# A change to a kernel

A Trainium2 kernel in raw Bass. Each change is traced through the code before it is run; then its result is given, and at the end why.

## The inputs

From the reference program:

~~~python
D_MODEL = 1024
BATCH = 1
SEQ = 1024
DEPTH = 1
CHUNK = 64
N_LEFT_CHUNKS = 8
BAND_CHUNKS = N_LEFT_CHUNKS + 1
BAND = BAND_CHUNKS * CHUNK
LEFT_PAD = N_LEFT_CHUNKS * CHUNK
MIX_WIDTH = D_MODEL
CONV_WIDTH = MIX_WIDTH // 2
ATTN_WIDTH = MIX_WIDTH - CONV_WIDTH
HEAD_DIM = 64
N_HEADS = ATTN_WIDTH // HEAD_DIM
CONV_GROUPS = 8
CONV_K = 3
REL_CLIP = 128
D_FF = -(-8 * D_MODEL // (3 * 256)) * 256
PROJ_WIDTH = 3 * CONV_WIDTH + 3 * ATTN_WIDTH
EPS = 1e-6
NEG_INF = -1e30
kernel_name = "hybrid_shortconv_chunkattn_sandwich_trunk"
_drawn_inputs = setup_inputs
def setup_inputs(seed: int = 0) -> dict:
    key = jax.random.key(seed)
    ks = jax.random.split(key, 14)
    f32 = jnp.float32
    def gain(k, n):
        return 1.0 + 0.1 * jax.random.normal(k, (DEPTH, n), f32)
    return {
        "x": jax.random.normal(ks[0], (BATCH, SEQ, D_MODEL), f32),
        "w_in": jax.random.normal(ks[1], (DEPTH, D_MODEL, PROJ_WIDTH), f32) * D_MODEL ** -0.5,
        "w_conv": jax.random.normal(ks[2], (DEPTH, CONV_WIDTH, CONV_K), f32) * CONV_K ** -0.5,
        "rel_bias": 0.5 * jax.random.normal(ks[3], (DEPTH, N_HEADS, 2 * REL_CLIP + 1), f32),
        "g_conv_out": gain(ks[4], CONV_WIDTH),
        "g_attn_out": gain(ks[5], ATTN_WIDTH),
        "w_out": jax.random.normal(ks[6], (DEPTH, MIX_WIDTH, D_MODEL), f32) * MIX_WIDTH ** -0.5,
        "g_pre_mix": gain(ks[7], D_MODEL),
        "g_post_mix": gain(ks[8], D_MODEL),
        "g_pre_ffn": gain(ks[9], D_MODEL),
        "g_post_ffn": gain(ks[10], D_MODEL),
        "w_ffn_in": jax.random.normal(ks[11], (DEPTH, D_MODEL, 2 * D_FF), f32) * D_MODEL ** -0.5,
        "w_ffn_out": jax.random.normal(ks[12], (DEPTH, D_FF, D_MODEL), f32) * D_FF ** -0.5,
    }
def setup_inputs(seed=0):
    import zlib
    import numpy as np
    out = dict(_drawn_inputs(seed))
    spreads = {}
    factors = {}
    for name, (base, spread) in spreads.items():
        noise = np.random.default_rng([zlib.crc32(name.encode()), seed]).standard_normal(out[name].shape)
        drawn = base * np.exp(spread * noise) if base else spread * noise
        out[name] = __import__('jax').numpy.asarray(drawn.astype(out[name].dtype))
    for name, factor in factors.items():
        out[name] = (out[name] * factor).astype(out[name].dtype)
    return out
~~~

## The kernel

This version passes the check below. Parts that the changes do not touch are left out, as marked.

~~~python
from contextlib import ExitStack, contextmanager
import concourse.bass as bass
from concourse import mybir
F32 = mybir.dt.float32
F32R = mybir.dt.float32r
I32 = mybir.dt.int32
ALU = mybir.AluOpType
ACT = mybir.ActivationFunctionType
P = 128
EPS = 1e-6
NEG = -1e30
class Chain:
    def __init__(self, engine, sem):
        self.engine, self.sem, self.count, self.base = engine, sem, 0, 0
    def __call__(self, instruction):
        instruction.then_inc(self.sem, 1)
        self.count += 1
        self.engine.wait_ge(self.sem, self.base + self.count)
    @contextmanager
    def loop(self, i, rounds, per_round):
        before = self.count
        self.base = i * per_round
        yield
        assert self.count - before == per_round, (self.count - before, per_round)
        self.base = 0
        self.count = before + rounds * per_round
def trunk_layer(nc, x, w_in, w_conv, rel_bias, g_conv_out, g_attn_out, w_out, g_pre_mix, g_post_mix,
                g_pre_ffn, g_post_ffn, w_ffn_in, w_ffn_out, out):
    _, SEQ, D = x.shape
    _, CONV, TAPS = w_conv.shape
    _, HEADS, REL = rel_bias.shape
    ATTN = g_attn_out.shape[1]
    FF = w_ffn_out.shape[1]
    HD = ATTN // HEADS
    CLIP = (REL - 1) // 2
    CHUNK = 64
    LEFT = 8 * CHUNK
    NT = SEQ // P
    KT = D // P
    PAIRS = HEADS // 2
    UNITS = 2 * NT
    BAND = LEFT + P
    STEPS = NT + 1
    HALF = SEQ // 2
    NF = FF // P
    assert CONV // P == PAIRS and NT == 8 and KT == 8 and HD == 64 and D == SEQ == 1024 and NF == 22
    FIRST = 2
    OUT0 = FIRST + 5 * (PAIRS - 1) + 3
    PASSES = [(0, 1, 2), (3, 4, 5), (6, 7)]
    ROWS = [0, 1, 2, 4, 5, 6, 7, 3] + [3, 7, 6, 5, 0, 1, 2, 4] + [4, 2, 1, 0, 3, 7, 6, 5]
    LOAD = list(range(8)) + [7, 6, 5, 4] + list(range(8, 12)) + [11, 10, 9, 8] + list(range(12, 16))
    AGAIN = 8
    FIN0 = OUT0 + max(LOAD) + 1
    NOUT = len(PASSES) * KT
    OPS = 7
    PLAIN = 2
    ROUNDS = NF - PLAIN
    OP0 = FIN0 + 2 * PLAIN
    W0 = OP0 + OPS * ROUNDS
    RAW0 = FIN0 // 2 + PLAIN
    NP = NF // 2
    CHUNKS = OPS * NP
    RING = 6
    SLOTS = 12
    LEAD = 9
    BY_TILE = 8
    x_d, out_d = x[0], out[0]
    win_d = w_in[0].rearrange("(k p) n -> p k n", p=P)
    wout_d = w_out[0]
    fin_d = w_ffn_in[0].rearrange("(k p) n -> p k n", p=P)
    fout_d = w_ffn_out[0]
    x2_d = nc.dram_tensor("x2_scratch", [SEQ, D], F32, kind="Internal").ap()
    a_d = nc.dram_tensor("act_scratch", [CHUNKS * P, 512], F32, kind="Internal").ap()
    t_d = nc.dram_tensor("weight_scratch", [4 * NP * P, 512], F32, kind="Internal").ap()
    ERW = BAND + P - 1
    ext_d = nc.dram_tensor("bias_scratch", [HEADS, ERW], F32, kind="Internal").ap()
    ctx = ExitStack()
    with ctx:
        def sb(name, shape, dt=F32):
            return ctx.enter_context(nc.sbuf_tensor(name, shape, dt))
        def sem(name):
            return ctx.enter_context(nc.semaphore(name))
        hT = sb("hT", [P, 2, KT, SEQ], F32R)
        with nc.sbuf_tensor("ws_plain", [P, 4, 2, D], F32) as ws_plain:
            pass
        ws = sb("ws", [P, 4, 2, D], F32R)
        raw = sb("raw", [P, 2, D])
        with nc.sbuf_tensor("arena", [P, NF * SEQ], F32) as arena:
            pass
        arena_r = sb("arena_r", [P, NF * SEQ], F32R)
        misc = sb("misc", [P, 4 * BAND])
        ident = sb("ident", [P, P])
        group = sb("group", [P, 2])
        params = sb("params", [P, PAIRS, 5])
        cur = sb("cur", [P, 5])
        nmax = sb("nmax", [P, 4])
        lsum = sb("lsum", [P, UNITS])
        osq = sb("osq", [P, UNITS])
        omax = sb("omax", [P, 1])
        o_raw = sb("o_raw", [P, NT, P])
        o_eps = sb("o_eps", [P, UNITS])
        ssq = sb("ssq", [P, 32])
        var = sb("var", [P, 16])
        rst = sb("rst", [P, 16])
        newt = sb("newt", [P, 16])
        mhalf = sb("mhalf", [P, 16])
        var_pool = sb("var_pool", [P, 1])
        xrs = sb("xrs", [P, NT])
        yrs = sb("yrs", [P, NT])
        x2rs = sb("x2rs", [P, NT])
        crs = sb("crs", [P, 16])
        gate = sb("gate", [P, 1])
        sq_junk = sb("sq_junk", [P, HD])
        psum = ctx.enter_context(nc.psum_tensor("psum", [P, 4 * 1024], F32))
        PP = [psum[:, n * 1024:(n + 1) * 1024] for n in range(4)]
        def row(n, width=SEQ, at=0):
            return arena[:, n * SEQ + at:n * SEQ + at + width]
        yT = 0
        BIAS = 8
        QN, KN = 13, 14
        V_ROWS = (18, 3, 15, 7)
        CV, CU, CR = 19, 20, 21
        cu = row(CU, SEQ + TAPS - 1)
        q_parts, k_parts = [[ws[:, slot, part, :] for part in range(2)] for slot in (2, 3)]
        bias = arena[:, BIAS * SEQ:BIAS * SEQ + HEADS * BAND]
        s_sb = [misc[:, n * BAND:(n + 1) * BAND] for n in range(2)] + [row(n, BAND) for n in (16, 17)]
        pT = [misc[:, (2 + n) * BAND:(3 + n) * BAND] for n in range(2)]
        turned = misc[:, :].rearrange("p (h b) -> p h b", b=BAND)
        ext = row(CR, ERW)[0:HEADS, :]
        relb = row(CU, REL)[0:HEADS, :]
        o_turned = row(16, 2 * P, BAND)
        JUNK = CV
        GPRE = 15
        g_rows, g_columns = row(12)[0:KT, 0:P], row(12, KT, P)
        def row_r(n):
            return arena_r[:, n * SEQ:(n + 1) * SEQ]
        first_w = [(row_r(13), row_r(14)), (row_r(16), row_r(17))]
        v_raw = [raw[:, 0, :], raw[:, 1, :], misc[:, 0:SEQ], misc[:, SEQ:2 * SEQ]]
        def v_weights(part, k):
            return ws[:, k // 2, part, k % 2 * 512:(k % 2 + 1) * 512]
        def v_tile(i, at=0, width=512):
            return row(V_ROWS[i // 2], width, i % 2 * 512 + at)
        def v_bank(i):
            return PP[3][:, (i + 1) % 2 * HALF:((i + 1) % 2 + 1) * HALF]
        YS, XS, ODD = (16, 19, 12), (13, 14, 17, 18), 21
        EVEN = [row(20), row(15), row(20), o_raw[:, :, :].rearrange("p i c -> p (i c)")]
        GPM, GPF = [misc[:, n * SEQ:(n + 1) * SEQ] for n in range(2)]
        junk_out = misc[:, 2 * SEQ:2 * SEQ + 512].bitcast(mybir.dt.bfloat16)
        T34, T12 = 0, 8
        even_h, odd_h = [[hT[:, part, :, :].rearrange("p k (m e s) -> p k m e s", e=2, s=P)[:, :, :, e, :]
                          for part in range(2)] for e in range(2)]
        t34 = [arena_r[:, T34 * SEQ:(T34 + KT) * SEQ].rearrange("p (k m a s) -> p k m a s", k=KT, a=2, s=P)[:, :, :, part, :]
               for part in range(2)]
        t12 = arena_r[:, T12 * SEQ:(T12 + 8) * SEQ].rearrange("p (b a k c) -> p b a k c", b=2, a=2, k=KT)
        def b_operand(i, part, k):
            if i == 0:
                return even_h[part][:, k]
            if i == 1:
# ... lines 159 to 165 left out
            if i == 5:
                return t34[part][:, 4 + k]
            return odd_h[part][:, 4 + k]
        def w_op(i):
            both = ws[:, ffn_slot(i // 2), i % 2, :]
            return both[:, 0:512], both[:, 512:1024]
        def out_op(c, part):
            slot = c % SLOTS
            if slot < 4:
                return w_op(2 * slot + part)
            both = hT[:, part, slot - 4, :]
            return both[:, 0:512], both[:, 512:1024]
        u2, u3, c22, s11, s4 = [misc[:, n * 512:(n + 1) * 512] for n in range(5)]
        s1, s2 = [o_raw[:, 4 * n:4 * n + 4, :].rearrange("p i c -> p (i c)") for n in range(2)]
        a11, a12, a21, a22 = [raw[:, gu, at:at + 512] for gu in range(2) for at in (0, 512)]
        s3 = a21
        w_raw = (a11, s2, s3, a12, s1, a22, s4)
        BANK = [psum[:, n * 512:(n + 1) * 512] for n in range(4)]
        def blocks(ap):
            return ap.rearrange("p (m s) -> p m s", s=P)
        sil = [misc[:, n * SEQ:(n + 1) * SEQ] for n in range(2)]
        ACT0, ACT1, SUMS, WOUT = 16, 17, 18, 20
        act11, act21, act12, act22 = [row(n, 512, at) for n in (ACT0, ACT1) for at in (0, 512)]
        as1, as2, as4, t4 = [row(n, 512, at) for n in (SUMS, SUMS + 1) for at in (0, 512)]
        as3 = act21
        wb11, wb12, wb21, wb22 = [row(n, 512, at) for n in (WOUT, WOUT + 1) for at in (0, 512)]
        t1 = wb12
        t2, t3 = [ws_plain[:, 3, 1, at:at + 512] for at in (0, 512)]
        raw_ring = [raw[:, 0, :], raw[:, 1, :], o_raw[:, :, :].rearrange("p i c -> p (i c)"), row(0), row(1), row(2)]
        EVEN_ROWS, ODD_ROWS, X2_ROWS, GPOST = 3, 7, 11, 19
        def a_block(p, i):
            return a_d[(p * NP + i) * P:(p * NP + i + 1) * P, :]
        def t_block(p, i):
            return t_d[((p - 1) * NP + i) * P:((p - 1) * NP + i + 1) * P, :]
        def out_bank(p, n):
            at = (p + 1) % 2 * 2048 + n * 512
            return psum[:, at:at + 512]
        def banks_for_h(n):
            if n < NT:
                return n % 3 * 1024, 512
            return {0: (2048, 512), 1: (2048, 512), 2: (2048, 512), 3: (0, 512), 4: (1024, 512),
                    5: (512, 1024), 6: (2560, 1024), 7: (512, 1024)}[n - NT]
        def h_psum(n, half):
            at, step = banks_for_h(n)
            return psum[:, at + half * step:at + half * step + 512]
        def h_parts(part, n):
            at, step = banks_for_h(n)
            to = hT[:, part, :, n % NT * P:(n % NT + 1) * P]
            if step == 512:
                return [(psum[:, at:at + 1024].rearrange("p (k s) -> p k s", s=P), to)]
            return [(h_psum(n, half).rearrange("p (k s) -> p k s", s=P), to[:, 4 * half:4 * half + 4, :])
                    for half in range(2)]
        def weights_ahead(c):
            if c < KT - 1:
                return (c + 1,)
            return (c + 3,) if 1 <= c % KT <= 4 and c >= KT else ()
        def ffn_slot(g):
            return (0, 2, 1, 3)[g % 4]
        def out_slot(c):
            return ((0, 2, 1, 3), (3, 1, 2, 0), (0, 2, 1, 3))[c // KT][c % 4]
        def first_a(c):
            both = ws[:, 3, c, :]
            return both[:, 0:3 * P], both[:, 512:512 + 3 * P]
        def a_at(c, tile):
            if c < 2:
                return [part[:, tile * P:(tile + 1) * P] for part in first_a(c)]
            return [hT[:, part, ROWS[c], tile * P:(tile + 1) * P] for part in range(2)]
        x_landed = [sem(f"x_landed{n}") for n in range(NT)]
        gpre_landed = sem("gpre_landed")
        g_turned = sem("g_turned")
        g_columns_made = sem("g_columns_made")
        g_spread = sem("g_spread")
        gpre_made = sem("gpre_made")
        h0_ready = sem("h0_ready")
        h0_psum = sem("h0_psum")
        h0_hi = sem("h0_hi")
        const_landed = sem("const_landed")
        rel_landed = sem("rel_landed")
        ext_stored = sem("ext_stored")
# ... lines 245 to 251 stand in the diff
        w_split = sem("w_split")
        chunk_used = sem("chunk_used")
        x_sq = sem("x_sq")
        x_rs = sem("x_rs")
        h_ready = sem("h_ready")
        hT_psum = sem("hT_psum")
        hT_hi = sem("hT_hi")
        hT_done = sem("hT_done")
        proj_free = sem("proj_free")
        v_landed = [sem(f"v_landed{n}") for n in range(4)]
        v_hi = sem("v_hi")
        v_split = sem("v_split")
        v_psum = sem("v_psum")
        v_copied = sem("v_copied")
        half_used = sem("half_used")
        half_free = [sem(f"half_free{n}") for n in range(2)]
        qk_high = sem("qk_high")
        qk_ready = sem("qk_ready")
        scores_psum = sem("scores_psum")
        biased = sem("biased")
        exp_done = sem("exp_done")
        pT_psum = sem("pT_psum")
        pT_act = sem("pT_act")
        pT_dve = sem("pT_dve")
        o_psum = sem("o_psum")
        o_copied = sem("o_copied")
        o_back = sem("o_back")
        o_sq = sem("o_sq")
        o_ready = sem("o_ready")
        tile_free = sem("tile_free")
        conv_sq = sem("conv_sq")
        conv_factors = sem("conv_factors")
        conv_rs = sem("conv_rs")
        conv_stat = sem("conv_stat")
        conv_var = sem("conv_var")
        o_var = sem("o_var")
        o_rs = sem("o_rs")
        y_rs = sem("y_rs")
        x2_rs = sem("x2_rs")
        pool_seq = sem("pool_seq")
        conv_norm = sem("conv_norm")
        conv_mixed = sem("conv_mixed")
        oT_psum = sem("oT_psum")
        oT_read = sem("oT_read")
        e_copied = sem("e_copied")
        t_first = sem("t_first")
        t_made = sem("t_made")
        t_hi = sem("t_hi")
        t_lo = sem("t_lo")
        s_made = sem("s_made")
        prod = sem("prod")
        p1_copied = sem("p1_copied")
        u2_made = sem("u2_made")
        u3_made = sem("u3_made")
        c22_made = sem("c22_made")
        c21_made = sem("c21_made")
        c12_made = sem("c12_made")
        sil1_done = sem("sil1_done")
        sil2_done = sem("sil2_done")
        acts_stored = sem("acts_stored")
        sa_made = sem("sa_made")
        s_stored = sem("s_stored")
        s3_stored = sem("s3_stored")
        ta_made = sem("ta_made")
        t_stored = sem("t_stored")
        wo_landed = sem("wo_landed")
        chunk_landed = [sem(f"chunk_landed{n}") for n in range(RING)]
        out_hi = sem("out_hi")
        out_split = sem("out_split")
        out_done = sem("out_done")
        first_copied = sem("first_copied")
        sums_ready = sem("sums_ready")
        root_ready = sem("root_ready")
        root_table = sem("root_table")
        sum2_made = sem("sum2_made")
        sum3_made = sem("sum3_made")
        q21_made = sem("q21_made")
        q22_made = sem("q22_made")
        q11_made = sem("q11_made")
# ... lines 331 to 359 left out
        def scores_at(u):
            if keys(u)[1] == BAND:
# ... lines 362 to 380 left out
        def pT_of(t, i):
            if i % 2 == 0:
                return turned[:, 2:4, :]
            if t < 2:
                return arena[:, 5 * SEQ:7 * SEQ].rearrange("p (h b) -> p h b", h=2)[:, :, 0:BAND]
            return bias[:, 0:2 * BAND].rearrange("p (h b) -> p h b", h=2)
# ... lines 387 to 397 left out
        def _(sp):
# ... lines 399 to 403 left out
            def col(w, at):
                return w[:, :, bass.ds(at, P)]
# ... lines 406 to 409 left out
            for n in range(NT):
# ... lines 411 to 414 left out
                if n == 5:
                    sp.wait_ge(v_split, 1)
                    load(0, win_d[:, :, o_q:o_q + P])
            sp.wait_ge(v_split, 2)
# ... lines 419 to 430 left out
                if g == OUT0 + 4:
                    sp.wait_ge(o_psum, PAIRS * NT)
                    sp.dma_start(GPM, g_post_mix[0].partition_broadcast(P)).then_inc(gmix_landed, 16)
                if g == OUT0 + 6:
                    sp.dma_start(GPF, g_pre_ffn[0].partition_broadcast(P)).then_inc(gmix_landed, 16)
                if OUT0 + 4 <= g < OUT0 + 8:
                    load_x(g - OUT0 - 4)
                if g - OUT0 in X_AFTER:
                    i = X_AFTER[g - OUT0]
                    sp.wait_ge(h_ready, NT + i - 3)
                    sp.wait_ge(x2_stored[i % 4], 16)
                    load_x(i)
            for j in range(PLAIN + 1):
                for gu in range(2):
                    free(j * 2 + FIN0 + gu)
                    load(gu, col(fin_d, j * P + gu * FF))
            with sp.Fori(1, ROUNDS) as n:
                for gu in range(2):
                    sp.wait_ge(w_split, n * OPS + OP0 - OPS + (4, 6)[gu])
                    load(gu, col(fin_d, n * P + PLAIN * P + gu * FF))
            for c in range(CHUNKS):
                p, i = c // NP, c % NP
                to = raw_ring[c % RING]
                if c < 3:
                    sp.wait_ge(w_split, W0 - 1)
                elif c < RING:
                    sp.wait_ge(prod, OPS * (ROUNDS - 1) + 3)
                else:
                    sp.wait_ge(out_split, 2 * (c - RING) + 2)
                if p == 0:
                    sp.wait_ge(acts_stored, 48 * (i + 1))
                if c == NP:
                    sp.wait_ge(s_stored, 48 * NP)
                    sp.wait_ge(s3_stored, 16 * NP)
                    sp.wait_ge(t_stored, 64 * NP)
                sp.dma_start(to[:, 0:512], a_block(p, i)).then_inc(chunk_landed[c % RING], 16)
                if 1 <= p <= 4:
                    b = t_block(p, i)
                else:
                    f, at = {0: (2 * i, 0), 5: (2 * i + 1, 0), 6: (2 * i + 1, 512)}[p]
                    b = fout_d[f * P:(f + 1) * P, at:at + 512]
                sp.dma_start(to[:, 512:1024], b).then_inc(chunk_landed[c % RING], 16)
            for n in range(4):
                src = row(EVEN_ROWS + n)
                if n < 3:
                    sp.wait_ge(out_ready, 6 + 2 * n)
                    sp.dma_start(out_d[2 * n * P:(2 * n + 1) * P, :], src).then_inc(last_stored, 16)
                    continue
                for half in (1, 0):
                    sp.wait_ge(out_ready, 12 - half)
                    sp.dma_start(out_d[2 * n * P:(2 * n + 1) * P, half * HALF:(half + 1) * HALF],
                                 src[:, half * HALF:(half + 1) * HALF]).then_inc(last_stored, 16)
            sp.wait_ge(last_stored, 80)
        @block.gpsimd
        def _(pool):
            nc.gpsimd.memset(ident[:, :], 0.0).then_inc(consts_made, 1)
            pool.wait_ge(consts_made, 1)
            nc.gpsimd.affine_select(out=ident[:, :], in_=ident[:, :], compare_op=ALU.not_equal, fill=1.0,
                                    base=0, pattern=[[-1, P]], channel_multiplier=1).then_inc(consts_made, 1)
            pool.wait_ge(consts_made, 2)
            nc.gpsimd.memset(group[:, :], 0.0).then_inc(consts_made, 1)
            pool.wait_ge(consts_made, 3)
            nc.gpsimd.memset(group[0:HD, 0:1], 1.0).then_inc(consts_made, 1)
            pool.wait_ge(consts_made, 4)
            nc.gpsimd.memset(group[HD:P, 1:2], 1.0).then_inc(consts_made, 1)
            pool.wait_ge(consts_made, 5)
            chain = Chain(pool, pool_seq)
            chain(nc.gpsimd.memset(mhalf[:, :], -0.5))
            def factors_to(y, v, n, done, value):
                nc.gpsimd.tensor_tensor(y, v, mhalf[:, 0:n], ALU.pow).then_inc(done, 1)
                pool.wait_ge(done, value)
            def x_factor(n):
                pool.wait_ge(x_sq, n + 1)
                v = crs[:, n:n + 1]
                chain(nc.gpsimd.tensor_scalar(v, ssq[:, n:n + 1], 1.0 / D, EPS, ALU.mult, ALU.add))
                factors_to(xrs[:, n:n + 1], v, 1, x_rs, n + 1)
            x_factor(0), x_factor(1)
            pool.dma_start(relb, rel_bias[0]).then_inc(rel_landed, 16)
# ... lines 509 to 519 stand in the diff
                pool.dma_start(params[:, :, 0:TAPS], w_conv[0].rearrange("(t p) k -> p t k", p=P)
                               ).then_inc(const_landed, 16)
                pool.dma_start(params[:, :, 3:4], g_conv_out[0].rearrange("(t p o) -> p t o", p=P, o=1)
                               ).then_inc(const_landed, 16)
# ... lines 524 to 542 stand in the diff
            nc.gpsimd.memset(b3[CHUNK:P, :, 0:CHUNK], NEG).then_inc(bias_ready, 1)
            def conv_norm_factors(t):
                pool.wait_ge(conv_var, t + 1)
                factors_to(crs[:, :], var[:, :], 16, conv_factors, t + 1)
            def o_norm_factors(t):
                pool.wait_ge(o_var, t + 1)
                factors_to(rst[:, :], o_eps[:, :], UNITS, o_rs, t + 1)
            for t in range(PAIRS - 1):
                conv_norm_factors(t)
                o_norm_factors(t)
            o_norm_factors(PAIRS - 1)
            conv_norm_factors(PAIRS - 1)
            def norm_factor(i, sums, factors, done):
                chain(nc.gpsimd.tensor_scalar(var_pool[:, :], sums[:, i:i + 1], 1.0 / D, EPS, ALU.mult, ALU.add))
                factors_to(factors[:, i:i + 1], var_pool[:, :], 1, done, i + 1)
            def y_factor(i):
                pool.wait_ge(y_sq, i + 1)
                norm_factor(i, ssq[:, 8:16], yrs, y_rs)
            def x2_factor(i):
                pool.wait_ge(x2_sq, i + 1)
                norm_factor(i, ssq[:, 16:24], x2rs, x2_rs)
            y, x2 = y_factor, x2_factor
            for step, i in ((y, 0), (y, 1), (x2, 0), (y, 2), (x2, 1), (x2, 2), (y, 3), (y, 4), (x2, 3),
                            (y, 5), (x2, 4), (x2, 5), (y, 6), (y, 7), (x2, 6), (x2, 7)):
                step(i)
            def load_w(i):
                for n in range(2):
                    pool.dma_start(row(WOUT + n), fout_d[(2 * i + n) * P:(2 * i + n + 1) * P, :]).then_inc(wo_landed, 16)
            pool.wait_ge(t_lo, 8)
            load_w(0)
            for i in range(NP):
                pool.wait_ge(ta_made, 4 * i + 4)
                for p, src in ((1, t2), (2, t3), (3, t4), (4, t1)):
                    pool.dma_start(t_block(p, i), src).then_inc(t_stored, 16)
                pool.wait_ge(act_done, 4 * i + 4)
                for p, src in ((0, act11), (5, act12), (3, act22)):
                    pool.dma_start(a_block(p, i), src).then_inc(acts_stored, 16)
                pool.wait_ge(sa_made, 4 * i + 2)
                pool.dma_start(a_block(2, i), as3).then_inc(s3_stored, 16)
                pool.dma_start(a_block(4, i), as1).then_inc(s_stored, 16)
                if i < NP - 1:
                    pool.wait_ge(t_stored, 64 * (i + 1))
                    load_w(i + 1)
                pool.wait_ge(sa_made, 4 * i + 4)
                for p, src in ((1, as2), (6, as4)):
                    pool.dma_start(a_block(p, i), src).then_inc(s_stored, 16)
            pool.wait_ge(acts_stored, 48 * NP)
            pool.wait_ge(s_stored, 48 * NP)
            pool.wait_ge(s3_stored, 16 * NP)
            pool.wait_ge(out_done, NP)
            pool.dma_start(row(GPOST), g_post_ffn[0].partition_broadcast(P)).then_inc(gffn_landed, 16)
            for n in range(4):
                pool.wait_ge(x2_stored[n], 16 * (NT // 4))
            for n in range(NT):
                tile = (1, 3, 5, 7, 0, 2, 4, 6)[n]
                pool.wait_ge(out_done, NP + 5 * n + 5)
                pool.dma_start(row(X2_ROWS + n), x2_d[tile * P:(tile + 1) * P, :]).then_inc(x2_landed[n], 16)
            def mean_factor(n):
                chain(nc.gpsimd.tensor_scalar(var_pool[:, :], var_pool[:, :], 1.0 / D, EPS, ALU.mult, ALU.add))
                factors_to(rst[:, n:n + 1], var_pool[:, :], 1, f_rs, n + 1)
            for n in range(4):
                pool.wait_ge(f_sq, n + 1)
                chain(nc.gpsimd.tensor_copy(var_pool[:, :], ssq[:, 24 + n:25 + n]))
                mean_factor(n)
            for n in range(4):
                pool.wait_ge(out_ready, n + 1)
                pool.dma_start(out_d[(2 * n + 1) * P:(2 * n + 2) * P, :], row(ODD_ROWS + n)).then_inc(out_stored[n], 16)
            def first_sum(n):
                pool.wait_ge(f_sq, 5 + n)
                v = ssq[:, 28 + n:29 + n]
                chain(nc.gpsimd.tensor_scalar(v, v, 1.0, EPS, ALU.mult, ALU.add))
            def even_factor(n, second, value):
                pool.wait_ge(f_sq, value)
                chain(nc.gpsimd.tensor_tensor(var_pool[:, :], second, ssq[:, 28 + n:29 + n], ALU.add))
                factors_to(rst[:, 4 + n:5 + n], var_pool[:, :], 1, f_rs, 5 + n)
            for n in range(4):
                first_sum(n)
            for n in range(3):
                even_factor(n, ssq[:, 16 + n:17 + n], 9 + n)
# ... lines 622 to 624 left out
        def _(pe):
# ... lines 626 to 644 left out
            def scores(t, s):
                (first, n), start = keys(2 * s), scores_at(2 * s)
                pieces = ((start, 512), (512, start + n)) if n == BAND else ((start, start + max(n, 256)),)
# ... lines 648 to 775 left out
            def values(i, steps, part):
                for j in steps:
                    if part != 1:
                        pe.wait_ge(v_hi, j + 1)
                    else:
                        pe.wait_ge(v_split, j + 1)
# ... lines 782 to 793 left out
            def spread_g():
# ... lines 795 to 797 left out
                for k in range(KT):
                    last = tr(PP[2][:, k * P:(k + 1) * P], g_columns[:, k:k + 1].broadcast_to([P, P]), ident[:, :])
                last.then_inc(g_spread, 1)
# ... lines 801 to 976 left out
                              stop=i == NP - 1 and a is al, skip_group_check=True)
                return last
            def bank_free(p, n):
                if p == 0 and n == 0:
                    pe.wait_ge(silu_done, PLAIN)
                    pe.wait_ge(act_done, 2 * PLAIN)
                if p == 1 and n == 0:
                    for done in (sil1_done, u2_made, c21_made, c12_made):
                        pe.wait_ge(done, ROUNDS)
                if p >= 2:
                    pe.wait_ge((first_copied, sum2_made, sum3_made, q21_made, q22_made)[p - 2], n + 1)
            for c in range(CHUNKS - BY_TILE):
                pe.wait_ge(out_split, 2 * c + 2)
                for n in range(4):
                    if c % NP == 0:
                        bank_free(c // NP, n)
                    last = out_tile(c, n)
                last.then_inc(out_done, 1)
            for n, at, end in ((0, 0, 512), (1, 0, 512), (2, 0, 512), (3, 0, 256), (3, 256, 512)):
                if at > 0:
                    pe.wait_ge(q11_made, 1)
                for c in range(CHUNKS - BY_TILE, CHUNKS):
                    if n == 0:
                        pe.wait_ge(out_split, 2 * c + 2)
                    last = out_tile(c, n, at, end, at > 0)
                last.then_inc(f_psum, 1)
        @block.scalar
        def _(act):
            go = nc.scalar.activation
            def high(g, slot, raw_slot, wait_used):
                act.wait_ge(raw_landed[raw_slot], (g // 2) * 16 + 16 if isinstance(g, int) else g)
                if wait_used is not None:
                    act.wait_ge(chunk_used, wait_used)
                go(ws[:, slot, 0, :], raw[:, raw_slot, :], ACT.Copy).then_inc(w_hi, 1)
            def high_r(landed, slot, raw_slot, wait_used):
                act.wait_ge(raw_landed[raw_slot], landed)
                act.wait_ge(chunk_used, wait_used)
                go(ws[:, slot, 0, :], raw[:, raw_slot, :], ACT.Copy).then_inc(w_hi, 1)
            last_junk = []
            def square(src, dst, acc, done, scale=1.0):
                if last_junk:
                    act.wait_ge(*last_junk[-1])
                go(dst, src, ACT.Square, scale=scale, accum_out=acc).then_inc(done[0], 1)
                last_junk.append(done)
            def high_hT(n):
                act.wait_ge(hT_psum, n + 1)
                for src, dst in h_parts(0, n):
                    last = go(dst, src, ACT.Copy)
                last.then_inc(hT_hi, 1)
            def sq_x(n):
                act.wait_ge(x_landed[n], 16)
                square(row(n), row(JUNK), ssq[:, n:n + 1], (x_sq, n + 1))
            def high_v(j):
                act.wait_ge(v_landed[j], 16)
                go(ws[:, j, 0, :], v_raw[j], ACT.Copy).then_inc(v_hi, 1)
            def copy_v(i):
                act.wait_ge(v_psum, i + 1)
                if i == 4:
                    act.wait_ge(h_ready, NT)
                go(v_tile(i), v_bank(i), ACT.Copy).then_inc(v_copied, 1)
            def high_first_w(g):
                act.wait_ge(raw_landed[g], 16)
                go(first_w[g][0], raw[:, g, :], ACT.Copy).then_inc(w_hi, 1)
            def high_half(half):
                act.wait_ge(hT_psum if half else h0_psum, 1)
                last = go(hT[:, 0, 4 * half:4 * half + 4, 0:P],
                          PP[0][:, half * 512:half * 512 + 512].rearrange("p (k s) -> p k s", s=P), ACT.Copy)
                last.then_inc(hT_hi if half else h0_hi, 1)
            act.dma_start(g_rows, g_pre_mix[0].rearrange("(k c) -> k c", c=P)).then_inc(gpre_landed, 16)
            sq_x(0), high_v(0), sq_x(1), high_half(0), high_half(1)
            high_v(1), high_v(2), high_hT(1), high_v(3)
            sq_x(2), sq_x(3), high_hT(2), copy_v(0), sq_x(4), copy_v(1)
            for i in range(3, NT):
                high_hT(i)
                if i + 2 < NT:
                    sq_x(i + 2)
                copy_v(i - 1)
            high_first_w(0), high_first_w(1)
            copy_v(NT - 1)
# ... lines 1056 to 1064 stand in the diff
            act.wait_ge(chunk_used, 2)
            go(k_parts[0], PP[2], ACT.Copy).then_inc(qk_high, 1)
            def exp(t, u):
                act.wait_ge(biased, unit(t, u) + 1)
                _, n = keys(u)
                go(s_sb[u % 4][:, 0:n], s_sb[u % 4][:, 0:n], ACT.Exp, bias=nmax[:, u % 4:u % 4 + 1],
                   accum_out=lsum[:, u:u + 1]).then_inc(exp_done, 1)
            def read_pT(t, i):
                n = min(keys(2 * i)[1], 512)
                act.wait_ge(pT_psum, tile(t, i) + 1)
                src = psum[:, 2048:2048 + 2 * P].rearrange("p (h x) -> p h x", h=2) if i == 0 else \
                    PP[2].rearrange("p (h x) -> p h x", h=2)[:, :, 0:n]
                go(pT_of(t, i)[:, :, 0:n], src, ACT.Copy).then_inc(pT_act, 1)
            def square_o(t, u):
                act.wait_ge(tile_free, tile(t, u // 2) + 2)
                if unit(t, u):
                    act.wait_ge(o_sq, unit(t, u))
                go(sq_junk[:, :], o_raw[:, u // 2, (u % 2) * HD:(u % 2 + 1) * HD], ACT.Square,
                   scale=HD ** -0.5, accum_out=osq[:, u:u + 1]).then_inc(o_sq, 1)
            def read_half(g, dst, half):
                at = half * HALF
                if half:
                    act.wait_ge(chunk_used, g + 1)
                else:
                    act.wait_ge(half_used, g - FIRST + 1)
                go(row(dst, HALF, at), half_bank(g, half), ACT.Copy).then_inc(half_free[half], 1)
            def read_hc(t, half):
                if t > 0:
                    act.wait_ge(conv_mixed, 2 * t - 1 + half)
                read_half(chunk(t, HC), CV, half)
            def high_in(g):
                high(g, g % 2, g % 2, g - 1)
            def high_q(t):
                act.wait_ge(scores_psum, t * NT + NT)
                for half in range(2):
                    act.wait_ge(half_free[half], chunk(t, Q) - FIRST + 1)
                go(q_parts[0], row(QN), ACT.Copy, scale=scale).then_inc(qk_high, 1)
            def high_k(t):
                for half in range(2):
                    act.wait_ge(half_free[half], chunk(t, K) - FIRST + 1)
                go(k_parts[0], row(KN), ACT.Copy).then_inc(qk_high, 1)
            def step(t, s):
                more = t < LAST
                if s == 0:
                    if t > 0:
                        read_hc(t, 0 if t == LAST else 1)
                    exp(t, 0)
                    exp(t, 1)
                    if more:
                        high_in(chunk(t, BG))
                    return
                if more and s in (5, 6):
                    read_half(chunk(t, Q), QN, s - 5)
                if more and s in (7, 8):
                    read_half(chunk(t, K), KN, s - 7)
                if not more and s == 1:
                    read_hc(LAST, 1)
                if more and s == NT:
                    high_q(t)
                read_pT(t, s - 1)
                if s < NT:
                    exp(t, 2 * s)
                    exp(t, 2 * s + 1)
                if s == 2:
                    high_in(chunk(t, Q if more else BG))
                if more and s == 4:
                    high_in(chunk(t, K))
                if more and s == 6:
                    high_in(chunk(t + 1, HC))
                if more and s == NT:
                    high_k(t)
                if not more and s == 6:
                    split_out_w(0)
                if not more and s == NT:
                    split_out_a(0)
                    split_out_w(1)
                if s in (3, 5, 7):
                    for u in range(2 * s - 6, 2 * s - 2):
                        square_o(t, u)
# ... lines 1144 to 1156 left out
            def spread_conv(t):
                act.wait_ge(conv_factors, t + 1)
                go(row(CR).rearrange("p (g d) -> p g d", d=HD),
                   crs[:, :].rearrange("p (g o) -> p g o", o=1).broadcast_to([P, 16, HD]), ACT.Copy
                   ).then_inc(conv_rs, 1)
            def square_conv(t):
                for half in range(2):
                    act.wait_ge(half_free[half], chunk(t, BG) - FIRST + 1)
                go(row(CU), row(CV), ACT.Square).then_inc(conv_sq, 1)
            def split_out_w(c):
# ... lines 1167 to 1169 left out
                go(ws[:, out_slot(c), 0, :], raw[:, g % 2, :], ACT.Copy).then_inc(w_hi, 1)
            def split_out_a(c):
# ... lines 1172 to 1180 left out
                go(hi, src, ACT.Copy).then_inc(a_hi, 1)
            def split_rest(r):
                go(hT[:, 0, r, 3 * P:], row(yT + r, 5 * P, 3 * P), ACT.Copy).then_inc(a_hi, 1)
# ... lines 1184 to 1188 left out
            def copy_y(i):
# ... lines 1190 to 1196 left out
                go(row(YS[i % 3]), PP[pair], ACT.Copy).then_inc(y_copied, 1)
# ... lines 1198 to 1204 left out
            def copy_even(m):
# ... lines 1206 to 1209 left out
                for half in range(1 if banks_for_h(n)[1] == 512 else 2):
                    width = SEQ if banks_for_h(n)[1] == 512 else 512
                    at = banks_for_h(n)[0] + half * banks_for_h(n)[1]
                    last = go(EVEN[m][:, half * 512:half * 512 + width], psum[:, at:at + width], ACT.Copy)
                last.then_inc(e_copied, 1)
            def high_t(m):
# ... lines 1216 to 1219 left out
                go(t34[0][:, :, m, :], EVEN[m].rearrange("p (k s) -> p k s", s=P), ACT.Copy).then_inc(t_hi, 1)
                go(t12[:, m // 2, 0, :, m % 2 * P:(m % 2 + 1) * P], row(ODD).rearrange("p (k s) -> p k s", s=P),
                   ACT.Copy).then_inc(t_hi, 1)
# ... lines 1223 to 1249 left out
            def silu(j):
                act.wait_ge(chunk_used, j * 2 + FIN0 + AGAIN + 1)
                go(sil[j], PP[2 * j], ACT.Silu).then_inc(silu_done, 1)
            MADE = {1: 3, 2: 2, 4: 1, 6: 4}
            def high_op(n, i, done, value):
# ... lines 1255 to 1259 left out
                go(w_op(i)[0], w_raw[i], ACT.Copy).then_inc(w_hi, 1)
            def next_op(n, i):
                high_op(n + 1, i, prod, n * OPS + i + 1)
            def copy_first(n):
                act.wait_ge(prod, n * OPS + 1)
                act.wait_ge(act_done, n * 2 + 2 * PLAIN)
                go(u2, BANK[0], ACT.Copy).then_inc(p1_copied, 1)
            def silu_even(n):
                act.wait_ge(prod, n * OPS + 4)
                act.wait_ge(act_done, n * 2 + 2 * PLAIN)
                go(s11, BANK[0], ACT.Silu).then_inc(sil1_done, 1)
            def silu_odd(n):
                act.wait_ge(c12_made, n + 1)
                go(u2, u2, ACT.Silu).then_inc(sil2_done, 1)
# ... lines 1274 to 1289 left out
            def high_chunk(c, done, value):
                act.wait_ge(chunk_landed[c % RING], 32 * (c // RING + 1))
                act.wait_ge(done, value)
                for part in range(2):
                    if c == 3 and part == 1:
                        act.wait_ge(t_stored, 64 * NP)
                    go(out_op(c, part)[0], raw_ring[c % RING][:, part * 512:(part + 1) * 512], ACT.Copy
# ... lines 1297 to 1305 left out
            def copy_out(n):
                act.wait_ge(out_done, NP)
                go(row(EVEN_ROWS + n, 512), out_bank(0, n), ACT.Copy).then_inc(first_copied, 1)
# ... lines 1309 to 1320 left out
            def last_root():
                act.wait_ge(f_sq, 13)
                act.wait_ge(sums_ready, 1)
                go(gate[:, :], ssq[:, 20:21], ACT.Sqrt, bias=ssq[:, 31:32]).then_inc(root_ready, 1)
# ... lines 1325 to 1336 left out
            for n in range(3):
                sq_even(n, 1)
                if n == 0:
                    act.wait_ge(f_rs, 4)
                    go(o_eps[:, 0:4], rst[:, 0:4], ACT.Sqrt).then_inc(root_table, 1)
            sq_last(0), sq_last(1), last_root()
        @block.vector
        def _(dve):
# ... lines 1345 to 1357 left out
            def low_v(j):
                dve.wait_ge(v_hi, j + 1)
                tt(ws[:, j, 1, :], v_raw[j], ws[:, j, 0, :].bitcast(F32), ALU.subtract).then_inc(v_split, 1)
# ... lines 1361 to 1377 left out
            dve.wait_ge(g_spread, 1)
# ... lines 1379 to 1408 left out
            def add_bias(t, u):
# ... lines 1410 to 1417 left out
                chain(nc.vector.tensor_tensor_reduce(
                    out=s_sb[u % 4][:, 0:n], in0=PP[u % 2][:, at:at + n],
                    in1=bias[:, (head + 1) * BAND - n:(head + 1) * BAND], scale=1.0, scalar=-3e38,
                    op0=ALU.add, op1=ALU.max, accum_out=omax[:, :]))
                ts(nmax[:, u % 4:u % 4 + 1], omax[:, :], -1.0, None, ALU.mult).then_inc(biased, 1)
            def read_pT(t, i):
                dve.wait_ge(pT_psum, tile(t, i) + 1)
                nc.vector.tensor_copy(pT_of(t, i)[:, :, 512:BAND], psum[:, 3072:3328].rearrange("p (h x) -> p h x", h=2)
# ... lines 1426 to 1541 left out
            def o_scale(t):
                dve.wait_ge(o_rs, t)
                tt(row(CR).rearrange("p (u d) -> p u d", d=HD),
                   o_raw[:, :, :].rearrange("p i (h d) -> p (i h) d", h=2),
                   rst[:, :].rearrange("p (u o) -> p u o", o=1).broadcast_to([P, UNITS, HD]),
# ... lines 1547 to 1850 left out
def kernel(**inputs):
# ... lines 1852 to 1856 left out
    for name in _INS:
        a = np.ascontiguousarray(inputs[name])
        arrays[f"in_{name}"] = a
        args.append(nc.dram_tensor(f"in_{name}", a.shape, mybir.dt.from_np(a.dtype), kind="ExternalInput").ap())
    out = nc.dram_tensor("out_0", inputs["x"].shape, F32, kind="ExternalOutput").ap()
    trunk_layer(nc, *args, out)
    return run_bass_kernel_spmd(nc, [arrays], core_ids=[0]).results[0]["out_0"]
~~~

## The check

Each version is built for the chip and then run in the instruction-level simulator with its race detector on. The run must end, and the outputs must be finite and agree with the reference within bounds. A version can fail by a data race, a semaphore race, a deadlock, NaN or inf, wrong values, a read of memory that it has not written, or a refusal by the build. The simulator fills memory that was never written with NaN and refuses most reads of bytes that still belong to an earlier tile.

## Change 1, to the kernel above

~~~diff
--- before.py
+++ after.py
@@ -245,7 +245,6 @@
         bias_landed = sem("bias_landed")
         ext_ready = sem("ext_ready")
         consts_made = sem("consts_made")
-        bias_turned = sem("bias_turned")
         bias_ready = sem("bias_ready")
         raw_landed = [sem(f"raw_landed{n}") for n in range(2)]
         w_hi = sem("w_hi")
@@ -509,11 +508,11 @@
             for i in range(2, 5):
                 x_factor(i)
             pool.wait_ge(rel_landed, 16)
-            near = P - 1 + CLIP
-            nc.gpsimd.tensor_copy(ext[:, near:ERW], relb[:, REL - 1:REL].broadcast_to([HEADS, ERW - near])
+            far = BAND - CLIP
+            nc.gpsimd.tensor_copy(ext[:, 0:far], relb[:, REL - 1:REL].broadcast_to([HEADS, far])
                                   ).then_inc(ext_ready, 1)
             pool.wait_ge(ext_ready, 1)
-            nc.gpsimd.tensor_copy(ext[:, 0:near], relb[:, CLIP + 1 - P:REL - 1]).then_inc(ext_ready, 1)
+            nc.gpsimd.tensor_copy(ext[:, far:ERW], relb[:, REL - 2:CLIP - P:-1]).then_inc(ext_ready, 1)
             pool.wait_ge(ext_ready, 2)
             pool.dma_start(ext_d, ext).then_inc(ext_stored, 16)
             with nc.allow_non_contiguous_dma("a few small parameters"):
@@ -524,19 +523,14 @@
                 pool.dma_start(params[:, :, 4:5], g_attn_out[0].rearrange("(t p o) -> p t o", p=P, o=1)
                                ).then_inc(const_landed, 16)
             pool.wait_ge(ext_stored, 16)
-            pool.wait_ge(v_split, 4)
+            pool.wait_ge(g_spread, 1)
             for n in range(2):
-                pool.dma_start(turned, bass.AP(ext_d.tensor, 4 * n * ERW, [[1, P], [ERW, 4], [1, BAND]])
+                pool.dma_start(bias[:, 4 * n * BAND:4 * (n + 1) * BAND].rearrange("p (h b) -> p h b", b=BAND),
+                               bass.AP(ext_d.tensor, 4 * n * ERW + P - 1, [[-1, P], [ERW, 4], [1, BAND]])
                                ).then_inc(bias_landed, 16)
-                if n == 0:
-                    for i in range(5, NT):
-                        x_factor(i)
-                    pool.wait_ge(bias_landed, 16)
-                    for h in range(4):
-                        nc.gpsimd.tensor_copy(bias[:, h * BAND:(h + 1) * BAND], turned[:, h, ::-1]
-                                              ).then_inc(bias_turned, 1)
-                        pool.wait_ge(bias_turned, h + 1)
-            pool.wait_ge(bias_turned, 8)
+            for i in range(5, NT):
+                x_factor(i)
+            pool.wait_ge(bias_landed, 32)
             b3 = bias.rearrange("p (h b) -> p h b", h=HEADS)
             nc.gpsimd.memset(b3[0:CHUNK, :, BAND - CHUNK:BAND], NEG).then_inc(bias_ready, 1)
             pool.wait_ge(bias_ready, 1)
@@ -1056,9 +1050,6 @@
             act.wait_ge(v_psum, NT)
             high(FIRST, 0, 0, None)
             high(FIRST + 1, 1, 1, None)
-            act.wait_ge(bias_landed, 32)
-            for h in range(4):
-                go(bias[:, (4 + h) * BAND:(5 + h) * BAND], turned[:, h, ::-1], ACT.Copy).then_inc(bias_turned, 1)
             scale = HD ** -0.5
             act.wait_ge(chunk_used, 1)
             go(q_parts[0], PP[1], ACT.Copy, scale=scale).then_inc(qk_high, 1)
~~~

### Trace

1. The hunks, in order.
   - Semaphores: `bias_turned` is removed.
   - Pool: `ext` (row 21, partitions 0-7) is filled with `far = BAND - CLIP` and a reversed slice of `relb` (row 20).
   - Pool: the wait `v_split, 4` becomes `g_spread, 1`. The two bias DMAs write `bias` directly with a partition step of -1 on the DRAM side. The reversing copies go. `x_factor(5..7)` follow both DMAs, then comes `bias_landed, 32`.
   - Scalar: the wait `bias_landed, 32` and four reversing copies go.

2. Sizes of the table. REL = 257, CLIP = 128, BAND = 640, ERW = 767. New `far` = 512, so `ext[:, 0:512]` takes `relb[256]`. The second copy writes `ext[:, 512:767]`, 255 elements, from `relb[:, 255:0:-1]`, indices 255 down to 1, also 255 elements. The stop `CLIP - P` is 0 with step -1, so it excludes index 0 and does not wrap. The shapes agree.

3. Are the values the same? Old: `near` = 255, `ext[j] = relb[j+1]` for j < 255, and `relb[256]` beyond. `turned[p,h,b] = ext[p+b]`, reversed, gives bias[p,b] = ext[p+639-b] = relb[min(256, p+640-b)]. New: bias[p,b] = ext[127-p+b]. With m = 127-p+b, m < 512 gives relb[256]; otherwise relb[255-(m-512)] = relb[640+p-b]. The condition m < 512 is p+640-b > 255.
   - p=0, b=639: m=766, relb[1]; old relb[1].
   - p=127, b=639: m=639, relb[128]; old relb[128].
   - p=127, b=0: m=0, relb[256]; old the same.
   - p=0, b=385: m=512, relb[255]; old relb[255].

   The two tables match everywhere.

4. Bounds of the DRAM read. The offset is `4*n*ERW + 127`. For n=0 the lowest address is 127-127+0 = 0; the highest is 127 + 3*767 + 639 = 3067, the last element of four rows. For n=1 both shift by 3068, and the end is 6135 of 6136 elements. Nothing leaves the tensor or a head's row. The store `ext_d` is complete before the read: `pool.wait_ge(ext_stored, 16)` stays ahead of the loop.

5. Legality of the operands. The negative step of one element per partition sits on the DRAM side; the SBUF destination has partitions in dim 0 and steps [BAND,4],[1,BAND] inside the row. This obeys the Trainium skill's DMA page, which takes the partition from dim 0 of an SBUF pattern. The last dim is contiguous, so each DMA makes 128*4 = 512 runs, 32 data descriptors per engine over 16 engines. Source rows overlap, and a source may repeat. No cast occurs, F32 to F32. Whether the builder takes a negative outer step on a hand-built DRAM pattern is not shown; the Trainium skill does not say for DRAM. The reversed slice on Pool is of the same kind as the former `turned[:, h, ::-1]`, with explicit ends.

6. Pool copies inside `ext`: the second is ordered after the first by `ext_ready, 1`, and the store follows `ext_ready, 2`. The two write disjoint ranges, all on partitions 0-7.

7. Who owns the bytes of `bias` when the DMA now arrives? `bias` is arena 8192 to 13312, exactly rows 8 to 12. n=0 writes 8192:10752, n=1 writes 10752:13312. Row 12 begins at 12288, so `g_rows` (partitions 0-7, 0:128) and `g_columns` (128:136) lie inside n=1. `spread_g` reads `g_columns` with eight transposes, and `last.then_inc(g_spread, 1)` is on the last. The skill's TensorE page has matmuls start and complete in program order, so `g_spread` 1 covers all eight. `g_rows` feeds the one transpose whose result makes `g_columns`, so it is consumed before the eight by that data dependence. The new `pool.wait_ge(g_spread, 1)` closes this.

8. Do other early buffers lie in rows 8-12? Printed ones are: x in rows 0-7 (`sq_x` reads `row(n)`), JUNK 19, GPRE 15, `first_w` 13, 14, 16, 17, `V_ROWS` 18, 3, 15, 7, relb 20, ext 21. Could the normalized h live in rows 8 on? The lines that write it are left out. Yet `copy_v(2)` overwrites row 3 after `high_hT(3)`, meaning after tile 3 has been transposed, a placement that fits h made in place. `T12`, `XS` and `YS` belong to phases after attention. No printed line puts an early write in rows 8-11.

9. The dropped `v_split, 4`. It protected `misc`, where `turned` overlaid `v_raw[2]` and `v_raw[3]`. The bias DMAs no longer touch `misc`, so that hazard goes. Later writers of `misc` are the scores: DVE writes `s_sb[0..1]` only after PE's `scores_psum`, and PE has waited for `v_split` 4 before that, so DVE's own `low_v` reads are done; each `low_v(j)` waits `v_hi, j + 1`, so Scalar's reads are done too. Scalar writes `pT` only after `pT_psum`, which descends from DVE's scores. Nothing there needed the removed waits.

10. Counting. `bias_landed` gets 16 twice with both DMAs in flight. Nobody printed waits for 16 any longer; `pool.wait_ge(bias_landed, 32)` is the full total, so the skill's warning about intermediate counts with a shared semaphore does not bite. The two destinations are disjoint.

11. The masks. `b3` memsets to NEG come after `bias_landed, 32`, so DMA data cannot land over them, and the second waits `bias_ready, 1`. `bias_ready` still reaches 2 after all bias writes. Scalar used to write heads 4-7 and joined through `bias_turned, 8`; all writes now pass through the one join on Pool. The consumer's wait in `add_bias` or before it is in left-out lines.

12. Deadlock? `x_factor(5)` needs `x_sq` 6, from `sq_x(5)` after `high_hT(3)`, which needs tile 3's factor, given by `x_factor(2..4)` earlier on Pool. The new block ahead of it is `g_spread`, which DVE also waits for early and which depends on `gpre_landed` from Scalar's first DMA. It needs none of factors 5-7. For `x_factor(7)`, `sq_x(7)` follows `high_hT(5)`, needing factor 5, issued just before. `pool_seq` counts keep their order. No cycle.

13. Does Scalar's lost wait expose `relb` or `ext`? It implied that Pool was done with rows 20 and 21. Scalar's printed writes there are `spread_conv` after `conv_factors`, produced by Pool itself later, and `square_conv` late in a step. DVE's conv writes to `cu` are left out; if any precede the bias wait and leaned on Scalar's, they would be exposed, but no printed line shows this. Scalar's next actions touch `ws` slots 2 and 3, guarded by `chunk_used, 1` and `2`, and `v_psum, NT`.

14. Leftover use of the name `bias_turned`: all printed uses are removed by the diff, and none remains.

15. Weighing. The table arithmetic is identical, bounds are exact, and counts and ordering close. The riskiest new access is the n=1 DMA over row 12's gain scratch, closed by `pool.wait_ge(g_spread, 1)`. The residue is the negative DRAM step and the unseen early DVE lines. The forecast is a pass.

Verdict before the run: it passes the check (chance of passing: 84 in 100).

### Result

The version was refused by the build.

~~~text
ValueError: I-503: neuron-cc cannot compile the DMA traced at kernel.py:528. Its source access pattern on bias_scratch is [[-1, 128], [767, 4], [1, 640]] ([step, count] in elements, after Bass reshaped it to match the other side), starting at element 127. Dim 0 has a step of -1, and only a later dim may step backwards through DRAM. Issue one DMA for each step of dim 0, or copy in forward order and reorder afterwards (a matmul with a flipped identity reverses the partitions of finite values).
  line 1854, in kernel: return run_bass_kernel_spmd(nc, [arrays], core_ids=[0]).results[0]["out_0"]
~~~

## Trying a fix

The message refuses the source of the bias DMA: `[[-1, 128], [767, 4], [1, 640]]` on `bias_scratch` from element 127, the `n == 0` pass. Change 1 wrote this as `[[-1, P], [ERW, 4], [1, BAND]]`; its `-1` in dim 0 is the fault. Step 5 left that legality open; the element arithmetic of steps 3 and 4 holds.

The repair tried here must still give partition p `ext[127 - p + b]`, with a positive outer step. Each head's 767-element row can be stored 128 times end to end. An outer step of 766 then moves one copy on and one element back: `127 + 766 * p + b` equals `767 * p + (127 - p + b)`. This keeps direct landing in `bias` and contiguous runs. Stepping the last dim backwards would need one descriptor per element.

~~~diff
--- before.py
+++ after.py
@@ -74,5 +74,5 @@
     t_d = nc.dram_tensor("weight_scratch", [4 * NP * P, 512], F32, kind="Internal").ap()
     ERW = BAND + P - 1
-    ext_d = nc.dram_tensor("bias_scratch", [HEADS, ERW], F32, kind="Internal").ap()
+    ext_d = nc.dram_tensor("bias_scratch", [HEADS, P * ERW], F32, kind="Internal").ap()
     ctx = ExitStack()
     with ctx:
@@ -515,5 +515,7 @@
             nc.gpsimd.tensor_copy(ext[:, far:ERW], relb[:, REL - 2:CLIP - P:-1]).then_inc(ext_ready, 1)
             pool.wait_ge(ext_ready, 2)
-            pool.dma_start(ext_d, ext).then_inc(ext_stored, 16)
+            pool.dma_start(ext_d.rearrange("h (r j) -> h r j", j=ERW),
+                           ext.rearrange("h (o j) -> h o j", o=1).broadcast_to([HEADS, P, ERW])
+                           ).then_inc(ext_stored, 16)
             with nc.allow_non_contiguous_dma("a few small parameters"):
                 pool.dma_start(params[:, :, 0:TAPS], w_conv[0].rearrange("(t p) k -> p t k", p=P)
@@ -527,5 +529,5 @@
             for n in range(2):
                 pool.dma_start(bias[:, 4 * n * BAND:4 * (n + 1) * BAND].rearrange("p (h b) -> p h b", b=BAND),
-                               bass.AP(ext_d.tensor, 4 * n * ERW + P - 1, [[-1, P], [ERW, 4], [1, BAND]])
+                               bass.AP(ext_d.tensor, 4 * n * P * ERW + P - 1, [[ERW - 1, P], [P * ERW, 4], [1, BAND]])
                                ).then_inc(bias_landed, 16)
             for i in range(5, NT):
~~~

Both bias reads now step forward in every dim. Within a head the offset runs from 127 to 127 + 127 * 766 + 639 = 98048, inside 98176 stored elements. The store names each destination element once, and `ext_stored` still orders it before the reads. New risks are the zero-step broadcast as a DMA source and about 3.1 MB of DRAM scratch. The early wait on `g_spread` and unseen users of rows 8 to 12 remain the larger doubt. Chance of passing: 77 in 100.

The patched version passed the check.

The run confirms that forward steps of `ERW - 1` over repeated rows pass the build and give the right table; the patched version was not run on a chip. The patch cures the fault. It keeps direct landing in `bias`, the dropped reversing copies and the new wait on `g_spread`. It gives up the small scratch: the store writes 128 copies of each row. The printed code shows no second place to mend.

## Why change 1 failed

The rule comes from the message: in a DMA's DRAM access pattern, dim 0 may not step backwards; only a later dim may. The kernel before the change kept to it by reading forwards with `[[1, P], [ERW, 4], [1, BAND]]` and reversing on chip with `turned[:, h, ::-1]`.

On a chip. The build refuses this version, so no program exists and nothing reaches a chip.

The trace in hindsight. Step 5 left the deciding point open. It named it, "Whether the builder takes a negative outer step on a hand-built DRAM pattern is not shown", yet listed that step under the legality of the operands as if its place "on the DRAM side" spoke for it. The skill rule it cited, partitions from dim 0 alone, governs the SBUF side and settles nothing about a DRAM step. Step 15 then called this part of the "residue" and forecast a pass. It was wrong to call the n=1 DMA over row 12 "the riskiest new access": the negative step was the one that failed, and it fails for n=0 already.

The printed code held a signal: the old lines read forwards through DRAM and spent eight reversing copies on two engines. Comparing `[[1, P], ...]` with `[[-1, P], ...]` isolates the one new kind of DRAM pattern. The comparison in step 5 with `turned[:, h, ::-1]` concerned compute operands in SBUF and lent a DMA source no support.

The arithmetic of steps 2 to 4 recounts correctly. The check never reached the ordering argued in steps 7 to 13 in the refused version. The patched version keeps the `g_spread` wait and still leaves out the waits that change 1 dropped, and no race was reported for it. Step 13's list of Scalar's printed writes to rows 20 and 21 leaves out `copy_even`, which writes `EVEN[m]`, row 20 for m = 0 and 2; the refusal does not turn on it.

To carry over. When a change moves a reversal into a DMA's DRAM pattern, check which dim carries the negative step: the build refuses it in dim 0. Replicated rows read with a step of row length minus one give the same skew with a positive step.
